# A change to a kernel

A Trainium2 kernel in raw Bass. Each change is traced through the code before it is run; then its result is given, and at the end why.

## The inputs

From the reference program:

~~~python
D_MODEL = 1024
BATCH = 1
SEQ = 256
DEPTH = 1
GRID_W = 64
HEAD_DIM = 64
NA_HEADS = 8
NA_KH_MAX = 8
NA_KW = 16
NA_WIDTH = NA_HEADS * HEAD_DIM
SWA_Q_HEADS = 8
SWA_KV_HEADS = 2
SWA_WINDOW = 128
SWA_BLOCK = 128
SWA_Q_WIDTH = SWA_Q_HEADS * HEAD_DIM
SWA_KV_WIDTH = SWA_KV_HEADS * HEAD_DIM
ROPE_THETA = 500000.0
ROPE_DIM = HEAD_DIM // 4
D_FF = 4 * D_MODEL
IN_WIDTH = 3 * NA_WIDTH + SWA_Q_WIDTH + 2 * SWA_KV_WIDTH + 2 * D_MODEL
IN_SPLITS = [
    NA_WIDTH,
    2 * NA_WIDTH,
    3 * NA_WIDTH,
    3 * NA_WIDTH + SWA_Q_WIDTH,
    3 * NA_WIDTH + SWA_Q_WIDTH + SWA_KV_WIDTH,
    3 * NA_WIDTH + SWA_Q_WIDTH + 2 * SWA_KV_WIDTH,
    3 * NA_WIDTH + SWA_Q_WIDTH + 2 * SWA_KV_WIDTH + D_MODEL,
]
DEEPNORM_ALPHA = (2.0 * DEPTH) ** 0.25
DEEPNORM_BETA = (8.0 * DEPTH) ** -0.25
LN_EPS = 1e-5
MASK_VALUE = -1e30
DEPTH_2 = 2
N_A = DEPTH_2 // 2
N_B = DEPTH_2 - N_A
POOL_WINDOWS = (2, 4, 8, 16)
N_POOL_GROUPS = len(POOL_WINDOWS)
N_KV_HEADS = 4
WINDOW = 128
def setup_inputs(seed=0):
    out = dict(first_inputs(seed))
    for name, value in second_inputs(seed + 1).items():
        if name != "x":
            out[name + "_2"] = value
    return out
def setup_inputs(seed=0):
    import zlib
    import numpy as np
    out = dict(_drawn_inputs(seed))
    spreads = {}
    factors = {'b_in': 6.442,
     'na_rpb': 8.0,
     'swa_sink': 8.0,
     'w_branch_swa': 2.695,
     'b_ff1': 3.956,
     'sinks_2': 3.289,
     'ffn_conv_b_2': 3.724}
    for name, (base, spread) in spreads.items():
        noise = np.random.default_rng([zlib.crc32(name.encode()), seed]).standard_normal(out[name].shape)
        drawn = base * np.exp(spread * noise) if base else spread * noise
        out[name] = __import__('jax').numpy.asarray(drawn.astype(out[name].dtype))
    for name, factor in factors.items():
        out[name] = (out[name] * factor).astype(out[name].dtype)
    return out
~~~

## The kernel

This version passes the check below. Parts that the changes do not touch are left out, as marked.

~~~python
from contextlib import ExitStack
import numpy as np
import concourse.bass as bass
from concourse import mybir
F32 = mybir.dt.float32
F32R = mybir.dt.float32r
I32 = mybir.dt.int32
ALU = mybir.AluOpType
ACT = mybir.ActivationFunctionType
AX_X = mybir.AxisListType.X
P = 128
T = 256
TT = T // P
D = 1024
DC = D // P
HD = 64
# ... lines 17 to 34 left out
RING = 3
U_QKV = 0
U_GATE = U_QKV + 9
U_BRANCH = U_GATE + 8
U_WOUT = U_BRANCH + 4
U_FF = U_WOUT + 4
PAIRS1 = F1 // (2 * P)
U_POOL = U_FF + 2 * PAIRS1
U_GLU0 = U_POOL + 1
PAIRS2 = F2 // (2 * P)
U_KV = U_GLU0 + 3 * PAIRS2
U_Q = U_KV + 2
U_WO = U_Q + 4
U_GLU1 = U_WO + 4
N_UNITS = U_GLU1 + 3 * PAIRS2
def output_tile_units():
    units = list(range(U_QKV, U_BRANCH)) + list(range(U_WOUT, U_FF))
    units += [U_FF] + [U_FF + 1 + 2 * j for j in range(PAIRS1 - 1)]
    for base in (U_GLU0, U_GLU1):
        units += [base, base + 1]
        units += [base + 2 + 3 * j + k for j in range(PAIRS2 - 1) for k in (0, 1)]
# ... lines 56 to 61 stand in the diff
X_LN0, X_O1, X_MIXED, X_LN1, X_POOL, X_FFN0, X_KV, X_Q, X_O2, X_FFN1 = range(10)
SWA_ORDER = [0, 4, 1, 5, 2, 6, 3, 7]
ORDER_2 = [0, 4, 1, 5, 2, 6, 3, 7, 8, 12, 9, 13, 10, 14, 11, 15]
PARAM_WIDTHS = [
    ("ln0_g", DC), ("ln0_b", DC), ("b_in", 34), ("b_out", DC), ("ln1_g", DC), ("ln1_b", DC),
    ("b_ff1", F1 // P), ("b_ff2", DC), ("ln2_g", DC), ("ln2_b", DC),
    ("mix_pre0", DC), ("mix_pre1", DC), ("mix_post0", DC), ("mix_post1", DC), ("pool_scale", DC),
    ("kv_g", DC), ("ffn_pre0", DC), ("ffn_pre1", DC), ("ffn_post0", DC), ("ffn_post1", DC),
    ("conv0", 16 * PAIRS2), ("conv1", 16 * PAIRS2), ("sink1", HEADS_SWA), ("sink2", HEADS_2),
# ... lines 71 to 76 left out
    at, out = 0, {}
# ... lines 78 to 88 left out
        self.eng, self.sem, self.n, self.offset = eng, sem, 0, 0
# ... lines 90 to 98 left out
class Straight:
# ... lines 100 to 103 left out
    def up(self, q):
        return q
    def pair(self, j):
        return j
class Looped:
# ... lines 109 to 114 left out
    def up(self, q):
        return q + self.ups * self.i
    def pair(self, j):
        return j + self.pairs * self.i
STRAIGHT = Straight()
GLU_ROUNDS = (PAIRS2 - 5) // 2
def build(nc, x, w_stream, params, consts, bands, rpb, positions, out):
    ctx = ExitStack()
    with ctx:
        def sb(name, shape, dt=F32):
            return ctx.enter_context(nc.sbuf_tensor(name, shape, dt))
        def sem(name):
            return ctx.enter_context(nc.semaphore(name))
# ... lines 128 to 138 left out
        neg_half = sb("neg_half", [P, TT])
# ... lines 140 to 146 left out
        raw = proj[:, 0:DC, :]
# ... lines 148 to 150 left out
        v_tok = sb("v_tok", [P, TT, HEADS_NA * HD])
        v_tok_swa = sb("v_tok_swa", [P, TT, P])
# ... lines 153 to 171 left out
        x_tok = gates[:, 0:8, :].rearrange("p (t c) n -> p t (c n)", t=TT)
        xn_tok = gates[:, 8:16, :].rearrange("p (t c) n -> p t (c n)", t=TT)
        h_tok = xn_tok
        out_tok = x_tok
        pos_i = probs[0][:, 0:T].bitcast(I32)
        tmp_rot = [gates[:, 12:14, :], gates[:, 14:16, :]]
        angle = [scores[0][:, 0:T], scores[0][:, T:2 * T], scores[1][:, 0:T], scores[1][:, T:2 * T]]
        v_tok2 = v_tok[:, :, 0:4 * HD]
        up = [ctx.enter_context(nc.psum_tensor(f"up{b}", [P, 2 * T], F32)) for b in range(RING)]
# ... lines 181 to 187 stand in the diff
        bias_landed = sem("bias_landed")
        w_landed = [sem(f"w_landed{s}") for s in range(RING)]
        w_hi_ready = sem("w_hi_ready")
        w_lo_ready = sem("w_lo_ready")
        unit_done = sem("unit_done")
        up_read = sem("up_read")
        x_hi_ready = sem("x_hi_ready")
        x_ready = sem("x_ready")
# ... lines 196 to 222 left out
        mean_done = sem("mean_done")
        mean_col = sem("mean_col")
        mean_off = sem("mean_off")
        normed_ready = sem("normed_ready")
        res_act_ready = sem("res_act_ready")
# ... lines 228 to 273 left out
        def twice(ap):
            return ap.unsqueeze(1).to_broadcast([P, 2, T])
# ... lines 276 to 295 left out
                return None
            return engine.tensor_tensor(total[:, 0, :], total[:, 0, :], total[:, 1, :], ALU.add)
        def add_squares(engine, e, chain, k, step):
            ins = add_group(engine, e, chain, sq[:, 0:2, :], sq, step, lambda gr: e.wait_ge(sq_ready, 4 * k + gr + 1))
            if ins is not None:
                ins.then_inc(sum_ready, 1)
        def mean_total(k):
            return rows[(k + 1) % 2][:, :].rearrange("p (t n) -> p t n", t=2)
        DOWN_BASE = {U_FF: 0, U_POOL: 3, U_GLU0: 6, U_GLU1: 9}
# ... lines 305 to 311 stand in the diff
                    sp.dma_start(par[:, :], params).then_inc(par_landed, 16)
            sp.dma_start(con[:, :], consts).then_inc(con_landed, 16)
            sp.dma_start(pos_i[:, :], positions.partition_broadcast(P)).then_inc(pos_landed, 16)
            for rr in range(2):
                first = GRID_ROWS - 3 - rr
                sp.dma_start(bias_na[rr * GRID_W:(rr + 1) * GRID_W, :, :],
                             rpb[:, :, first * GRID_W:(first + BIAS_ROWS) * GRID_W]).then_inc(bias_landed, 16)
            rounds = N_UNITS // RING - 1
            with sp.Fori(0, rounds) as i:
                for s in range(RING):
                    sp.wait_ge(w_lo_ready, s + 1 + RING * i)
                    sp.dma_start(w32[s][:, :], w_stream[bass.ds(RING + s + RING * i, 1), :, :].rearrange("a p n -> p (a n)"))\
                        .then_inc(w_landed[s], 16)
            for n in range(RING * (rounds + 1), N_UNITS):
                sp.wait_ge(w_lo_ready, n - RING + 1)
                sp.dma_start(w32[n % RING][:, :], w_stream[n]).then_inc(w_landed[n % RING], 16)
            for t in range(TT):
                sp.wait_ge(out_act_ready, t + 1)
                sp.wait_ge(out_dve_ready, t + 1)
                sp.dma_start(out[t * P:(t + 1) * P, :], out_tok[:, t, :]).then_inc(out_stored, 16)
            sp.wait_ge(out_stored, 16 * TT)
        @block.gpsimd
        def _(pool):
# ... lines 335 to 340 left out
            g.affine_select(out=ident[:, :], in_=ident[:, :], compare_op=ALU.not_equal, fill=1.0, base=0,
# ... lines 342 to 360 left out
            def add_residual(index):
                for gr in (1, 2):
                    pool.wait_ge(scaled_ready, 4 * index + gr + 1)
                    g.tensor_tensor(res[:, 2 * gr:2 * gr + 2, :], res[:, 2 * gr:2 * gr + 2, :],
                                    raw[:, 2 * gr:2 * gr + 2, :], ALU.add).then_inc(pool_added, 1)
            def add_values(k, wait_group):
                for step in range(1, 4):
                    ins = add_group(g, pool, chain, mean_total(k), raw, step, wait_group)
# ... lines 369 to 380 left out
            residual_plus_bias("b_out", X_LN0)
            for h in range(16):
                normalise(h, [(0, T), (T, 2 * T)])
            add_values(LN1, lambda gr: pool.wait_ge(up_read, UP_INDEX[U_WOUT + gr] + 1))
            inverse_root(LN1, var_ready)
            for c in range(DC):
                pool.wait_ge(normed_ready, c + 1)
                chain.link(g.tensor_scalar(res[:, c, :], raw[:, c, :], pcol("ln1_b", c), ALPHA, ALU.add, ALU.mult))
# ... lines 389 to 391 left out
            add_values(LN2, lambda gr: pool.wait_ge(raw_ready, gr + 1))
            inverse_root(LN2, var_ready)
            for c in range(4, DC):
                pool.wait_ge(normed_ready, DC + c + 1)
                g.tensor_scalar(res[:, c, :], raw[:, c, :], 1.0, pcol("ln2_b", c), ALU.mult, ALU.add)\
# ... lines 397 to 402 left out
            def glu_products(rounds):
# ... lines 404 to 410 left out
                with pool.Fori(0, (PAIRS2 - 1) // 2) as i:
# ... lines 412 to 425 left out
            glu_products(PAIRS2)
# ... lines 427 to 429 left out
        def _(act):
            chain = Chain(act, act_chain)
            a = nc.scalar
            def split(at, n):
                s = n % RING
                if n >= RING:
                    act.wait_ge(unit_done, at.unit(n - RING + 1))
# ... lines 437 to 444 left out
            def next_split(at, n):
                if n + RING < N_UNITS:
                    split(at, n + RING)
            split(STRAIGHT, 0)
            act.wait_ge(ln0_shift, 1)
            a.activation(xn_tok[:, 0, :], x_tok[:, 0, :], ACT.Identity, bias=stat[:, S_LN0, 4:5],
# ... lines 451 to 453 left out
            for c in range(DC):
                if c % 2 == 0:
                    act.wait_ge(ln0_turned, c // 2 + 1)
                a.activation(res[:, c, :], down[c // 2][:, (c % 2) * T:(c % 2 + 1) * T], ACT.Identity,
# ... lines 458 to 463 left out
            for n in range(U_QKV, U_GATE):
                act.wait_ge(unit_done, n + 1)
                for t in range(2):
                    ins = a.activation(proj[:, 2 * n + t, :], up[n % RING][:, t * T:(t + 1) * T], ACT.Identity,
                                       bias=pcol("b_in", 2 * n + t))
                ins.then_inc(up_read, 1)
# ... lines 470 to 481 left out
            def probs_out(h, width):
# ... lines 483 to 485 left out
                a.activation(probs_t[h % 2][:, 0:width], down[2][:, 0:width], ACT.Copy).then_inc(pt_ready, 1)
            def attention_out(h, fill, chunk):
                act.wait_ge(o_done, h + 1)
                bank = (down[3], aux)[chunk % 2]
# ... lines 490 to 495 left out
            for h in range(16):
                if h == 0:
                    act.wait_ge(small_ready, 1)
                if h % 2 == 1:
                    n = U_GATE + h // 2
                    act.wait_ge(unit_done, n + 1)
                    for t in range(2):
                        c = 2 * (n - U_GATE) + t
                        ins = a.activation(gates[:, c, :], up[n % RING][:, t * T:(t + 1) * T], ACT.Tanh,
                                           bias=half_gate_bias[:, c:c + 1], scale=0.5)
                    ins.then_inc(up_read, 1)
# ... lines 507 to 509 left out
                if h % 2 == 1:
                    next_split(STRAIGHT, U_GATE + h // 2)
# ... lines 512 to 514 left out
            for half in range(2):
                next_split(STRAIGHT, U_BRANCH + 2 * half)
                for gr in range(2 * half, 2 * half + 2):
                    act.wait_ge(mixed_ready, gr + 1)
                    a.activation(x_hi[X_MIXED % 2][:, 2 * gr:2 * gr + 2, :], raw[:, 2 * gr:2 * gr + 2, :], ACT.Copy,
                                 scale=0.5).then_inc(x_hi_ready, 1)
                next_split(STRAIGHT, U_BRANCH + 2 * half + 1)
            def squares_of_sum(k, index):
                for gr in range(4):
                    square(k, gr, raw[:, 2 * gr:2 * gr + 2, :], raw_ready, 4 * index + gr + 1)
            def squares_of_units(k, units):
                for gr in range(4):
                    if units == U_WO and gr < 3:
                        next_split(STRAIGHT, units + gr)
                    square(k, gr, raw[:, 2 * gr:2 * gr + 2, :], up_read, UP_INDEX[units + gr] + 1)
# ... lines 530 to 533 left out
            squares_of_units(LN1, U_WOUT)
            for c in range(DC):
                act.wait_ge(normed_ready, c + 1)
                a.activation(x_hi[X_LN1 % 2][:, c, :], raw[:, c, :], ACT.Identity, bias=pcol("ln1_b", c))\
                    .then_inc(x_hi_ready, 1)
            next_split(STRAIGHT, U_WOUT + 3)
            def relu_square(at, n, j):
                s = n % RING
                act.wait_ge(unit_done, at.unit(n + 1))
                if j:
                    act.wait_ge(mid_ready, at.pair(j))
                for t in range(2):
                    ins = a.activation(relu_v[:, t, :], up[s][:, t * T:(t + 1) * T], ACT.Relu,
                                       bias=pdyn("b_ff1", 2 * at.pair(j) + t))
                ins.then_inc(up_read, 1)
                act.wait_ge(up_read, at.up(UP_INDEX[n] + 1))
# ... lines 550 to 562 left out
            squares_of_sum(LN2, 0)
            act.wait_ge(stat_done, MIXPRE0)
            for c in range(DC):
                act.wait_ge(normed_ready, DC + c + 1)
                ins = a.activation(sq[:, c, :], raw[:, c, :], ACT.Square, bias=pcol("ln2_b", c))
                if c % 2:
                    ins.then_inc(sq_ready, 1)
                if c < 4:
                    a.activation(res[:, c, :], raw[:, c, :], ACT.Identity, bias=pcol("ln2_b", c))\
# ... lines 572 to 574 left out
            for half in range(2):
                act.wait_ge(res_turned, 2 * half + 1)
                a.activation(h_tok[:, 0, half * 2 * T:(half + 1) * 2 * T], down[half][:, :], ACT.Copy,
# ... lines 578 to 597 left out
            def glu_pair(at, base, layer, j):
                first = PAIRS2 * layer
                units = (base + 3 * j - 1, base + 3 * j) if j else (base, base + 1)
                for kind in range(2):
                    act.wait_ge(up_read, at.up(UP_INDEX[units[kind]] + 1))
# ... lines 603 to 613 left out
                if j < PAIRS2 - 1:
# ... lines 615 to 617 left out
                if j == PAIRS2 - 1:
                    next_split(at, units[1])
                if j:
                    next_split(at, base + 3 * j + 1)
            def glu(base, layer):
                next_split(STRAIGHT, base)
                glu_pair(STRAIGHT, base, layer, 0)
                glu_pair(STRAIGHT, base, layer, 1)
                glu_pair(STRAIGHT, base, layer, 2)
                with act.Fori(0, GLU_ROUNDS) as i:
                    at = Looped(i, 4, 2)
                    glu_pair(at, base, layer, 3)
                    glu_pair(at, base, layer, 4)
                for j in range(3 + 2 * GLU_ROUNDS, PAIRS2):
                    glu_pair(STRAIGHT, base, layer, j)
            fill(FFNPRE0, 0, [("ffn_pre0", X_FFN0)])
            glu(U_GLU0, 0)
            squares_of_sum(FFNPOST0, 2)
            next_split(STRAIGHT, U_GLU0 + 3 * PAIRS2 - 1)
# ... lines 637 to 660 left out
            for t in range(TT):
                act.wait_ge(out_turned, 2 * t + 1)
                a.activation(out_tok[:, t, 0:2 * T], down[2 * t][:, :], ACT.Copy).then_inc(out_act_ready, 1)
        @block.tensor
        def _(pe):
            m = nc.tensor.matmul
            def product(out_ap, w_cols, slot, xh, xl, first, last):
                m(out_ap, w_hi[slot][:, w_cols:w_cols + P], xl, start=first, stop=False, skip_group_check=True)
                m(out_ap, w_hi[slot][:, w_cols:w_cols + P], xh, start=False, stop=False, skip_group_check=True)
                return m(out_ap, w_lo[slot][:, w_cols:w_cols + P], xh, start=False, stop=last, skip_group_check=True)
            def tile(at, n, t, fill, chunks_from=None):
# ... lines 672 to 679 stand in the diff
                    ins = product(up[s][:, t * T:(t + 1) * T], c * UC + t * P, s, x_hi[fill % 2][:, c, :],
                                  x_lo[fill % 2][:, c, :], c == 0, c == DC - 1)
                if t == 1:
                    ins.then_inc(unit_done, 1)
# ... lines 684 to 691 stand in the diff
                    for w in (w_hi[s], w_lo[s]):
                        for t in range(2):
                            m(up[s][:, t * T:(t + 1) * T], w[:, c * UC + t * P:c * UC + (t + 1) * P],
                              x_hi[fill % 2][:, c, :], start=(c == 0 and t == 0 and w is w_hi[s]), stop=False,
                              skip_group_check=True)
                for c in range(DC):
                    pe.wait_ge(x_ready, DC * fill + c + 1)
                    for t in range(2):
                        ins = m(up[s][:, t * T:(t + 1) * T], w_hi[s][:, c * UC + t * P:c * UC + (t + 1) * P],
                                x_lo[fill % 2][:, c, :], start=False, stop=(c == DC - 1), skip_group_check=True)
                ins.then_inc(unit_done, 1)
# ... lines 703 to 705 left out
            def sum_unit(at, n, j, slots, first, last):
                s = n % RING
                pe.wait_ge(w_lo_ready, at.unit(n + 1))
                for o in range(DC):
                    for c in range(2):
                        ins = product(down[o // 2][:, (o % 2) * T:(o % 2 + 1) * T], c * D + o * P, s,
# ... lines 712 to 715 left out
                ins.then_inc(unit_done, 1)
            def statistics(k, with_mean):
# ... lines 718 to 720 left out
                for t in range(TT):
                    ins = m(aux[:, t:t + 1], sq[:, 0, t * P:(t + 1) * P], inv_d[:, :], start=(t == 0), stop=True,
                            skip_group_check=True)
                if with_mean:
                    pe.wait_ge(mean_ready, k + 1)
                    for t in range(TT):
                        ins = m(aux[:, 2 + t:3 + t], mean_total(k)[:, 0, t * P:(t + 1) * P], inv_d[:, :], start=False,
                                stop=True, skip_group_check=True)
                ins.then_inc(stat_done, 1)
            def spread_column(out_ap, k, col):
                for t in range(TT):
                    ins = m(out_ap[:, t * P:(t + 1) * P], stat[:, k, col + t:col + t + 1].to_broadcast([P, P]), ident[:, :],
                            start=True, stop=True, skip_group_check=True)
                return ins
# ... lines 735 to 741 stand in the diff
            pe.wait_ge(xn_ready, 2)
            for c in range(DC):
                for t in range(TT):
                    ins = nc.tensor.transpose(down[c // 2][:, (c % 2) * T + t * P:(c % 2) * T + (t + 1) * P],
                                              xn_tok[:, t, c * P:(c + 1) * P], ident[:, :])
                if c % 2:
                    ins.then_inc(ln0_turned, 1)
            for n in range(U_QKV, U_GATE):
                if n == 0:
# ... lines 751 to 756 stand in the diff
                for kc in range(TT):
                    col = (tl % 2) * T + kc * P
                    ins = nc.tensor.transpose(down[2 + tl // 2][:, col:col + P], proj[:, 8 + tl, kc * P:(kc + 1) * P],
                                              ident[:, :])
                if tl % 2:
                    ins.then_inc(v_turned, 1)
            pe.wait_ge(con_landed, 16)
            for tl in range(4):
                if tl == 0:
                    pe.wait_ge(up_read, 8)
                ins = m(down[tl // 2][:, (tl % 2) * T:(tl % 2 + 1) * T], ccol("perm1", 0, P), proj[:, 12 + tl, :],
# ... lines 768 to 770 left out
            pe.wait_ge(up_read, 9)
            m(aux[:, 0:T], ccol("perm1", 0, P), proj[:, 16, :], start=True, stop=True, skip_group_check=True)\
                .then_inc(rot_done, 1)
            for kc in range(TT):
                ins = nc.tensor.transpose(aux[:, T + kc * P:T + (kc + 1) * P], proj[:, 17, kc * P:(kc + 1) * P], ident[:, :])
            ins.then_inc(v_turned, 1)
            def score(h, q_tile, k_tile, half, plan):
                if h >= 2:
                    pe.wait_ge(s_ready, h - 1)
                rows_ = slice(half * HD, (half + 1) * HD)
                for k, (col, t, keys) in enumerate(plan):
                    ins = m(down[h % 2][:, col:col + keys], proj[rows_, q_tile, t * P:(t + 1) * P],
                            proj[rows_, k_tile, 0:keys], start=(k == 0), stop=True, skip_group_check=True)
                ins.then_inc(s_done, 1)
            def turn(h, plan):
# ... lines 786 to 788 left out
                for src, dst in plan:
                    ins = nc.tensor.transpose(down[2][:, dst:dst + P], probs[h % 2][:, src:src + P], ident[:, :])
                ins.then_inc(pt_done, 1)
            def attend(h, step, fill, half, v, plan):
                pe.wait_ge(pt_ready, h + 1)
                if half == 0 and step // 2 >= 2:
                    pe.wait_ge(x_ready, DC * fill + step // 2 - 1)
                bank = (down[3], aux)[(step // 2) % 2]
                for k, (kc, src, width, q0) in enumerate(plan):
                    ins = m(bank[half * HD:(half + 1) * HD, q0:q0 + width], v(kc), probs_t[h % 2][:, src:src + width],
# ... lines 799 to 801 left out
            full_turn = [(t * T + kc * P, kc * T + t * P) for kc in range(TT) for t in range(TT)]
            full_attend = [(kc, kc * T, T, 0) for kc in range(TT)]
# ... lines 804 to 812 left out
            def attend1(h):
                if h == 0:
                    pe.wait_ge(v_ready, 3)
                    pe.wait_ge(rot_read, 3)
                def v(kc):
                    if h < 8:
                        return v_tok[:, kc, h * HD:(h + 1) * HD]
                    return v_tok_swa[:, kc, (h % 2) * HD:(h % 2 + 1) * HD]
# ... lines 821 to 830 stand in the diff
                if h:
                    attend1(h - 1)
            attend1(15)
            for q in range(4):
                n = U_BRANCH + q
                s = n % RING
                pe.wait_ge(w_lo_ready, n + 1)
                branch = q % 2
                pe.wait_ge(x_ready, DC * X_O1 + 4 * branch + 4)
                for o in range(4):
# ... lines 841 to 843 left out
                    for c in range(4):
                        ins = product(down[b][:, (o % 2) * T:(o % 2 + 1) * T], c * 512 + o * P, s,
                                      x_hi[X_O1 % 2][:, 4 * branch + c, :], x_lo[X_O1 % 2][:, 4 * branch + c, :],
                                      c == 0 and o % 2 == 0, c == 3)
                ins.then_inc(unit_done, 1)
# ... lines 849 to 853 left out
            statistics(LN1, True)
            spread(LN1, True)
# ... lines 856 to 868 left out
            statistics(LN2, True)
            spread(LN2, True)
            for half in range(2):
                for t in range(TT):
                    for c in range(4):
                        if t == 0:
                            pe.wait_ge((res_act_ready, res_pool_ready)[half], c + 1)
                        ins = nc.tensor.transpose(down[2 * t + half][:, c * P:(c + 1) * P],
                                                  res[:, 4 * half + c, t * P:(t + 1) * P], ident[:, :])
# ... lines 878 to 880 left out
            pe.wait_ge(up_read, UP_INDEX[U_GLU0])
# ... lines 882 to 896 left out
            for gr in range(4):
                pe.wait_ge(x_ready, DC * X_POOL + 2 * gr + 2)
                for o in range(2):
                    for c in range(2):
                        ins = product(down[gr][:, o * T:(o + 1) * T], gr * 512 + c * 256 + o * P, n % RING,
# ... lines 902 to 905 left out
            ins.then_inc(unit_done, 1)
            statistics(MIXPOST0, False)
            spread(MIXPOST0, False)
            def glu(base, fill, k_pre, k_post):
                layer = (U_GLU0, U_GLU1).index(base)
                first_unit(base, fill)
                tile(STRAIGHT, base + 1, 0, fill)
                statistics(k_pre, False)
                tile(STRAIGHT, base + 1, 1, fill)
                spread(k_pre, False)
                def units(at, j):
                    unit(at, base + 3 * j - 1, fill)
                    unit(at, base + 3 * j, fill)
                    pe.wait_ge(mid_ready, PAIRS1 + PAIRS2 * layer + at.pair(j))
                    sum_unit(at, base + 3 * j + 1, j - 1, 2, j == 1, False)
                for j in range(1, 3):
                    units(STRAIGHT, j)
                with pe.Fori(0, (PAIRS2 - 3) // 2) as i:
# ... lines 924 to 926 left out
                pe.wait_ge(mid_ready, PAIRS1 + PAIRS2 * (layer + 1))
                sum_unit(STRAIGHT, base + 3 * PAIRS2 - 1, PAIRS2 - 1, 2, False, True)
                statistics(k_post, False)
                spread(k_post, False)
            glu(U_GLU0, X_FFN0, FFNPRE0, FFNPOST0)
# ... lines 932 to 936 left out
            def partners(n, first_tile):
                pe.wait_ge(up_read, UP_INDEX[n] + 1)
                for t in range(2):
                    ins = m(up[n % RING][:, t * T:(t + 1) * T], ccol("perm2", 0, P), proj[:, first_tile + t, :],
# ... lines 941 to 944 left out
            pe.wait_ge(up_read, UP_INDEX[U_KV + 1] + 1)
            for tl in range(2):
                for kc in range(TT):
                    ins = nc.tensor.transpose(down[2][:, tl * T + kc * P:tl * T + (kc + 1) * P],
# ... lines 949 to 957 left out
            def score2(h):
                if h % 4 == 0:
                    pe.wait_ge(rot_ready, 3 + 2 + h // 4)
                score(16 + h, 4 + h // 2, h // 8, h % 2, causal)
            def attend2(h):
                kv = 2 * (h // 8) + h % 2
                attend(16 + h, h, X_O2, h % 2, lambda kc: v_tok2[:, kc, kv * HD:(kv + 1) * HD], causal_attend)
            def out_chunk(u, c):
                n = U_WO + u
# ... lines 967 to 973 stand in the diff
                    ins = product(up[s][:, t * T:(t + 1) * T], c * UC + t * P, s, x_hi[X_O2 % 2][:, c, :],
                                  x_lo[X_O2 % 2][:, c, :], c == 0 and t == 0, c == DC - 1)
                if c == DC - 1:
                    ins.then_inc(unit_done, 1)
            out_left = [(u, c) for u in range(3) for c in range(DC)]
            def out_chunks(h, most):
                for _ in range(most):
                    ready = [(u, c) for u, c in out_left if 2 * c + 4 <= h and h >= (1, 6, 10)[u]
                             and (u, c - 1) not in out_left]
                    if ready:
                        out_left.remove(ready[0])
                        out_chunk(*ready[0])
# ... lines 986 to 997 stand in the diff
                    pe.wait_ge(v_ready, 4)
                if h >= 8 or h % 2:
                    out_chunks(h, OUT_MOST)
                turn(16 + h, causal_turn)
                if h:
                    attend2(h - 1)
            attend2(15)
            for u, c in out_left:
# ... lines 1006 to 1010 left out
            for t in range(TT):
                for q in range(2):
                    b = 2 * t + q
                    for c in range(4):
                        if t == 0 and c % 2 == 0:
                            wait_added(pe, 3, 2 * q + c // 2)
                        ins = nc.tensor.transpose(down[b][:, c * P:(c + 1) * P],
# ... lines 1018 to 1020 left out
        def _(dve):
            v = nc.vector
            chain = Chain(dve, dve_chain)
            def split(at, n):
                s = n % RING
                dve.wait_ge(w_hi_ready, at.unit(n + 1))
                v.tensor_tensor(w_lo[s][:, :], w32[s][:, :], w_hi[s][:, :].bitcast(F32), ALU.subtract)\
                    .then_inc(w_lo_ready, 1)
            def next_split(at, n):
                if n + RING < N_UNITS:
                    split(at, n + RING)
# ... lines 1032 to 1038 stand in the diff
            for t in range(TT):
                ins = v.bn_aggr(mv[:, t, :], stats6[:, t, :])
            chain.link(ins)
            v.tensor_scalar(stat[:, S_LN0, 0:2], mv[:, :, 1], LN_EPS, None, ALU.add).then_inc(ln0_var, 1)
            dve.wait_ge(ln0_rstd, 1)
            v.scalar_tensor_tensor(out=stat[:, S_LN0, 4:6], in0=mv[:, :, 0], scalar=-1.0, in1=stat[:, S_LN0, 2:4],
                                   op0=ALU.mult, op1=ALU.mult).then_inc(ln0_shift, 1)
            dve.wait_ge(ln0_shift, 1)
            v.tensor_scalar(xn_tok[:, 1, :], x_tok[:, 1, :], stat[:, S_LN0, 3:4], stat[:, S_LN0, 5:6], ALU.mult, ALU.add)\
                .then_inc(xn_ready, 1)
            split(STRAIGHT, 0)
            for c in range(DC):
# ... lines 1051 to 1053 left out
                v.tensor_tensor(x_lo[0][:, c, :], res[:, c, :], x_hi[0][:, c, :].bitcast(F32), ALU.subtract)\
# ... lines 1055 to 1063 left out
            chain.link(v.tensor_scalar(angle[1], angle[1], ROUND_MAGIC, None, ALU.subtract))
# ... lines 1065 to 1077 left out
            for n in range(U_QKV, U_GATE):
                if n < U_GATE - 1:
                    next_split(STRAIGHT, n)
            def values_out(r, bank, dst, tiles, col=0):
                dve.wait_ge(v_turned, r)
                src = bank[:, col:col + tiles * T].rearrange("p (a k c) -> p a k c", a=tiles, k=TT)
# ... lines 1084 to 1096 left out
            values_out(1, down[2], v_dst(v_tok, 0, 2), 2)
            values_out(2, down[3], v_dst(v_tok, 2, 2), 2)
            for r in range(1, 4):
                if r == 3:
                    values_out(3, aux, v_dst(v_tok_swa, 0, 1), 1, col=T)
                bank, tiles, count = ((down[0], 12, 2), (down[1], 14, 2), (aux, 16, 1))[r - 1]
                rotate(r, bank, tiles, count, ccol("cos1", 0, T), ccol("sin1", 0, T))
            next_split(STRAIGHT, U_GATE - 1)
            def scores_out(h, bias, spans, neg_sink, width):
# ... lines 1106 to 1108 left out
                dst, src = scores[h % 2][:, 0:width], down[h % 2][:, 0:width]
# ... lines 1110 to 1132 left out
            def attention_out(fill, chunk):
                dve.wait_ge(x_hi_ready, hi_count[fill] + chunk + 1)
                bank = (down[3], aux)[chunk % 2]
                v.tensor_tensor(x_lo[fill % 2][:, chunk, :], bank[:, 0:T], x_hi[fill % 2][:, chunk, :].bitcast(F32),
                                ALU.subtract).then_inc(x_ready, 1)
# ... lines 1138 to 1150 left out
            for h in range(16):
                if h + 2 < 16:
                    scores1(h + 2)
                if h % 2 == 0 and h >= 2:
                    attention_out(X_O1, h // 2 - 1)
                    next_split(STRAIGHT, U_GATE + h // 2 - 1)
                if h + 2 < 16:
                    denominators(h + 2, h + 2 >= 8)
            next_split(STRAIGHT, U_GATE + 7)
# ... lines 1160 to 1170 stand in the diff
                    v.tensor_tensor(raw[:, 2 * gr:2 * gr + 2, :], raw[:, 2 * gr:2 * gr + 2, :], pair_view(scores[q][:, :]),
                                    ALU.add).then_inc(mixed_ready, 1)
                for q in range(2):
                    gr = 2 * half + q
                    dve.wait_ge(x_hi_ready, hi_count[X_MIXED] + gr + 1)
                    v.scalar_tensor_tensor(out=x_lo[X_MIXED % 2][:, 2 * gr:2 * gr + 2, :],
                                           in0=raw[:, 2 * gr:2 * gr + 2, :], scalar=0.5,
                                           in1=x_hi[X_MIXED % 2][:, 2 * gr:2 * gr + 2, :].bitcast(F32),
                                           op0=ALU.mult, op1=ALU.subtract).then_inc(x_ready, 2)
                next_split(STRAIGHT, U_BRANCH + 2 * half + 1)
# ... lines 1181 to 1185 left out
                dve.wait_ge(stat_done, k + 1)
                v.tensor_scalar(stat[:, k, 0:2], aux[:, 0:2], RMS_EPS, None, ALU.add).then_inc(var_ready, 1)
                rows_out(k)
            def layer_norm(k, g_name):
                dve.wait_ge(stat_done, k + 1)
                v.tensor_copy(stat[:, k, 6:8], aux[:, 2:4]).then_inc(mean_col, 1)
                dve.wait_ge(mean_col, k + 1)
                chain.link(v.tensor_tensor(stat[:, k, 4:6], stat[:, k, 6:8], stat[:, k, 6:8], ALU.mult))
# ... lines 1194 to 1205 stand in the diff
                    yield c
            def square_sum(k):
                for step in range(1, 4):
                    add_squares(v, dve, chain, k, step)
            def post_scale(k, g_name, index):
                for c in range(DC):
                    ins = v.scalar_tensor_tensor(out=raw[:, c, :], in0=raw[:, c, :], scalar=pcol(g_name, c),
                                                 in1=rows[k % 2][:, 0:T], op0=ALU.mult, op1=ALU.mult)
                    if c % 2:
                        ins.then_inc(scaled_ready, 1)
                    if c in (1, DC - 1):
                        dve.wait_ge(scaled_ready, 4 * index + c // 2 + 1)
                        v.tensor_tensor(res[:, c - 1:c + 1, :], res[:, c - 1:c + 1, :], raw[:, c - 1:c + 1, :], ALU.add)\
                            .then_inc(dve_added, 1)
            def lower(fills):
                for name, which in fills:
                    for c in range(DC):
                        dve.wait_ge(x_hi_ready, hi_count[which] + c + 1)
                        v.scalar_tensor_tensor(out=x_lo[which % 2][:, c, :], in0=res[:, c, :], scalar=pcol(name, c),
                                               in1=x_hi[which % 2][:, c, :].bitcast(F32), op0=ALU.mult,
                                               op1=ALU.subtract).then_inc(x_ready, 1)
            for gr in range(4):
                n = U_WOUT + gr
                dve.wait_ge(unit_done, n + 1)
                dve.wait_ge(res_b_ready, 4)
                v.tensor_tensor(raw[:, 2 * gr:2 * gr + 2, :], pair_view(up[n % RING][:, :]),
                                res[:, 2 * gr:2 * gr + 2, :], ALU.add).then_inc(up_read, 1)
                if gr < 3:
                    next_split(STRAIGHT, n)
                if gr >= 2:
                    add_squares(v, dve, chain, LN1, gr - 1)
            add_squares(v, dve, chain, LN1, 3)
            def lower_ln1(c):
                dve.wait_ge(x_hi_ready, hi_ready(X_LN1, c))
                v.scalar_tensor_tensor(out=x_lo[X_LN1 % 2][:, c, :], in0=raw[:, c, :], scalar=pcol("ln1_b", c),
                                       in1=x_hi[X_LN1 % 2][:, c, :].bitcast(F32), op0=ALU.add, op1=ALU.subtract)\
                    .then_inc(x_ready, 1)
            for c in layer_norm(LN1, "ln1_g"):
# ... lines 1244 to 1248 left out
            def relu_square(at, n, j):
# ... lines 1250 to 1252 left out
                v.tensor_tensor(mid_lo[s][:, :, :], relu_v, mid_hi[s][:, :, :].bitcast(F32), ALU.subtract)\
# ... lines 1254 to 1268 left out
            def sums_out(base, n_last, how, k):
                for gr in range(4):
                    if gr < 3:
                        dve.wait_ge(down_done, DOWN_BASE[base] + gr + 1)
                    else:
                        dve.wait_ge(unit_done, n_last + 1)
# ... lines 1275 to 1279 left out
            sums_out(U_FF, U_FF + 2 * PAIRS1 - 1,
                     lambda gr: v.tensor_tensor(raw[:, 2 * gr:2 * gr + 2, :], pair_view(down[gr][:, :]),
                                                res[:, 2 * gr:2 * gr + 2, :], ALU.add), LN2)
            for c in layer_norm(LN2, "ln2_g"):
# ... lines 1284 to 1292 left out
            for half in range(2):
                dve.wait_ge(res_turned, 2 * half + 2)
                v.tensor_scalar(h_tok[:, 1, half * 2 * T:(half + 1) * 2 * T], down[2 + half][:, :],
                                stat[:, MIXPRE0, 3:4], None, ALU.mult).then_inc(h_dve_ready, 1)
            for c in range(DC):
                dve.wait_ge(x_hi_ready, hi_ready(X_POOL, c | 1))
                v.scalar_tensor_tensor(out=x_lo[X_POOL % 2][:, c, :], in0=diff[c // 2][:, (c % 2) * T:(c % 2 + 1) * T],
                                       scalar=pcol("mix_pre0", c), in1=x_hi[X_POOL % 2][:, c, :].bitcast(F32),
                                       op0=ALU.mult, op1=ALU.subtract).then_inc(x_ready, 1)
            next_split(STRAIGHT, U_FF + 2 * PAIRS1 - 1)
            def pool_scaled(gr):
                for c in (2 * gr, 2 * gr + 1):
                    ins = v.tensor_scalar(raw[:, c, :], down[gr][:, (c % 2) * T:(c % 2 + 1) * T],
# ... lines 1306 to 1312 left out
            def glu_pair(at, base, layer, j, k_pre):
                first = PAIRS2 * layer
                units = [base + (3 * j - 1 if j else 0), base + (3 * j if j else 1)]
                for kind in range(2):
                    n = units[kind]
                    dve.wait_ge(unit_done, at.unit(n + 1))
                    v.tensor_tensor(glu_u[kind][:, :, 2:T + 2], pair_view(up[n % RING][:, :]),
                                    twice(rows[k_pre % 2][:, 0:T]), ALU.mult).then_inc(up_read, 1)
                    if kind == 0 and j >= 2:
                        next_split(at, base + 3 * (j - 1) + 1)
# ... lines 1323 to 1326 left out
                    dve.wait_ge(up_read, at.up(UP_INDEX[n] + 1))
# ... lines 1328 to 1332 left out
                                                         in1=glu_c[kind][:, t, :], op0=ALU.mult, op1=ALU.add)
                        if tap:
                            chain.link(ins)
                    ins.then_inc((glu_ready, conv_ready)[kind], 1)
                if j < PAIRS2 - 1:
                    next_split(at, units[1])
                dve.wait_ge(mid_hi_ready, PAIRS1 + at.pair(first + j + 1))
                v.tensor_tensor(mid_lo[j % 2][:, :, :], glu_m, mid_hi[j % 2][:, :, :].bitcast(F32), ALU.subtract)\
# ... lines 1341 to 1347 stand in the diff
                for j in range(3):
                    glu_pair(STRAIGHT, base, layer, j, k_pre)
                with dve.Fori(0, GLU_ROUNDS) as i:
                    at = Looped(i, 4, 2)
                    chain.enter(i, 4)
                    glu_pair(at, base, layer, 3, k_pre)
                    glu_pair(at, base, layer, 4, k_pre)
                chain.leave(GLU_ROUNDS)
                for j in range(3 + 2 * GLU_ROUNDS, PAIRS2):
                    glu_pair(STRAIGHT, base, layer, j, k_pre)
                sums_out(base, base + 3 * PAIRS2 - 1,
                         lambda gr: v.tensor_copy(raw[:, 2 * gr:2 * gr + 2, :], pair_view(down[gr][:, :])), k_post)
                norm_rows(k_post)
# ... lines 1361 to 1366 stand in the diff
            def projected(n, tiles):
                dve.wait_ge(unit_done, n + 1)
                v.tensor_tensor(proj[:, tiles:tiles + 2, :], pair_view(up[n % RING][:, :]),
                                twice(rows[MIXPRE1 % 2][:, 0:T]), ALU.mult).then_inc(up_read, 1)
                dve.wait_ge(up_read, UP_INDEX[n] + 1)
            projected(U_KV, 0)
            projected(U_KV + 1, 2)
            next_split(STRAIGHT, U_KV + 1)
            projected(U_Q, 4)
            rotate(4, up[U_KV % RING], 0, 2, cos2[:, :], sin2[:, :])
            values_out(4, down[2], v_dst(v_tok2, 0, 2), 2)
            next_split(STRAIGHT, U_Q)
            projected(U_Q + 1, 6)
            rotate(5, up[U_Q % RING], 4, 2, cos2[:, :], sin2[:, :])
            rotate(6, up[(U_Q + 1) % RING], 6, 2, cos2[:, :], sin2[:, :])
# ... lines 1382 to 1388 left out
            for h in range(16):
# ... lines 1390 to 1393 left out
                if h in (4, 8):
                    rotate(6 + h // 4, up[(U_Q + 1 + h // 4) % RING], 6 + 2 * (h // 4), 2, cos2[:, :], sin2[:, :])
# ... lines 1396 to 1401 left out
            for gr in range(4):
                n = U_WO + gr
                dve.wait_ge(unit_done, n + 1)
                v.tensor_copy(raw[:, 2 * gr:2 * gr + 2, :], pair_view(up[n % RING][:, :])).then_inc(up_read, 1)
# ... lines 1406 to 1416 left out
            for t in range(TT):
                dve.wait_ge(out_turned, 2 * t + 2)
                v.tensor_copy(out_tok[:, t, 2 * T:4 * T], down[2 * t + 1][:, :]).then_inc(out_dve_ready, 1)
# ... lines 1420 to 1423 left out
def weight_stream(i):
# ... lines 1425 to 1440 left out
    for half in range(2):
        for w in (i["w_branch_na"][0], swa):
            units.append(w[:, half * 512:(half + 1) * 512].reshape(4, P, 512).transpose(1, 0, 2).reshape(P, UNIT))
# ... lines 1444 to 1455 left out
def parameters(i):
# ... lines 1457 to 1459 left out
    def conv(layer):
        rows = np.concatenate([i["ffn_conv_w_2"][layer], i["ffn_conv_b_2"][layer][None]])
        return rows.reshape(4, 2, PAIRS2, 2, P).transpose(4, 2, 1, 3, 0).reshape(P, 16 * PAIRS2)
# ... lines 1463 to 1475 left out
def shape_constants():
# ... lines 1477 to 1483 left out
    half = HD // 8
    inv1 = np.power(np.float32(500000.0), -(np.arange(0, 2 * half, 2, dtype=np.float32)) / np.float32(2 * half))
    ang = np.arange(T, dtype=np.float32)[None] * inv1.astype(np.float32)[d % half]
    ang = np.where(d < 2 * half, ang.astype(np.float32).reshape(P, T), np.float32(0)).astype(np.float64)
    partner1 = np.where(d < half, p + half, np.where(d < 2 * half, p - half, p))[:, 0]
# ... lines 1489 to 1491 left out
    table = {
# ... lines 1493 to 1495 left out
        "cos1": np.cos(ang), "sin1": np.sin(ang) * np.where(d < half, -1.0, 1.0),
# ... lines 1497 to 1531 left out
~~~

## The check

Each version is built for the chip and then run in the instruction-level simulator with its race detector on. The run must end, and the outputs must be finite and agree with the reference within bounds. A version can fail by a data race, a semaphore race, a deadlock, NaN or inf, wrong values, a read of memory that it has not written, or a refusal by the build. The simulator fills memory that was never written with NaN and refuses most reads of bytes that still belong to an earlier tile.

## Change 1, to the kernel above

~~~diff
--- before.py
+++ after.py
@@ -56,6 +56,9 @@
     units += list(range(U_KV, U_GLU1))
     return sorted(units)
 UP_INDEX = {n: q for q, n in enumerate(output_tile_units())}
+def reads_before(n):
+    return max([UP_INDEX[m] + 1 for m in UP_INDEX if m < n and m % RING == n % RING], default=0)
+GATES_PAUSE = (5, 10)
 OUT_MOST = 3
 LN1, LN2, MIXPRE0, MIXPOST0, FFNPRE0, FFNPOST0, MIXPRE1, MIXPOST1, FFNPRE1, FFNPOST1 = range(10)
 S_LN0 = 10
@@ -181,7 +184,8 @@
         aux = ctx.enter_context(nc.psum_tensor("aux", [P, 2 * T], F32))
         down = [ctx.enter_context(nc.psum_tensor(f"down{b}", [P, 2 * T], F32)) for b in range(4)]
         diff = [*up, aux]
-        x_landed = sem("x_landed")
+        mean_bank = {LN1: down[0], LN2: up[0]}
+        x_landed = [sem(f"x_landed{t}") for t in range(TT)]
         par_landed = sem("par_landed")
         con_landed = sem("con_landed")
         pos_landed = sem("pos_landed")
@@ -305,7 +309,7 @@
         @block.sync
         def _(sp):
             for t in range(TT):
-                sp.dma_start(x_tok[:, t, :], x[t * P:(t + 1) * P, :]).then_inc(x_landed, 16)
+                sp.dma_start(x_tok[:, t, :], x[t * P:(t + 1) * P, :]).then_inc(x_landed[t], 16)
             for n in range(RING):
                 sp.dma_start(w32[n][:, :], w_stream[n]).then_inc(w_landed[n], 16)
                 if n == 0:
@@ -672,8 +676,8 @@
                 s = n % RING
                 if t == 0:
                     pe.wait_ge(w_lo_ready, at.unit(n + 1))
-                    if UP_INDEX[n] >= 2:
-                        pe.wait_ge(up_read, at.up(UP_INDEX[n] - 1))
+                    if reads_before(n):
+                        pe.wait_ge(up_read, at.up(reads_before(n)))
                 for c in range(DC):
                     if chunks_from is not None and t == 0:
                         pe.wait_ge(x_ready, chunks_from + c + 1)
@@ -684,8 +688,8 @@
             def first_unit(n, fill):
                 s = n % RING
                 pe.wait_ge(w_lo_ready, n + 1)
-                if UP_INDEX[n] >= 2:
-                    pe.wait_ge(up_read, UP_INDEX[n] - 1)
+                if reads_before(n):
+                    pe.wait_ge(up_read, reads_before(n))
                 for c in range(DC):
                     if c % 2 == 0 or fill != X_MIXED:
                         pe.wait_ge(x_hi_ready, hi_ready(fill, c))
@@ -735,7 +739,7 @@
             def spread(k, with_mean):
                 if with_mean:
                     pe.wait_ge(mean_col, k + 1)
-                    spread_column(down[0], k, 6).then_inc(mean_done, 1)
+                    spread_column(mean_bank[k], k, 6).then_inc(mean_done, 1)
                 pe.wait_ge(rstd_ready, k + 1)
                 spread_column(aux, k, 2).then_inc(rows_done, 1)
             pe.wait_ge(const_ready, 1)
@@ -751,6 +755,9 @@
                     first_unit(n, X_LN0)
                 else:
                     unit(STRAIGHT, n, X_LN0)
+            def gate_tile(k):
+                tile(STRAIGHT, U_GATE + k // 2, k % 2, X_LN0)
+            gate_tile(0)
             pe.wait_ge(up_read, 6)
             pe.wait_ge(x_ready, DC)
             for tl in range(4):
@@ -821,10 +828,12 @@
                 attend(h, h, X_O1, h % 2, v, full_attend)
             score1(0)
             score1(1)
+            gate_tile(1)
             for h in range(16):
                 if h + 2 < 16:
                     score1(h + 2)
-                tile(STRAIGHT, U_GATE + h // 2, h % 2, X_LN0)
+                if h not in GATES_PAUSE:
+                    gate_tile(h + 2 - sum(h > pause for pause in GATES_PAUSE))
                 if h == 0:
                     pe.wait_ge(v_ready, 2)
                 turn(h, full_turn)
@@ -967,7 +976,7 @@
                 s = n % RING
                 if c == 0:
                     pe.wait_ge(w_lo_ready, n + 1)
-                    pe.wait_ge(up_read, UP_INDEX[n] - 2)
+                    pe.wait_ge(up_read, reads_before(n))
                     pe.wait_ge(rot_read, 6 + u)
                 pe.wait_ge(x_ready, DC * X_O2 + c + 1)
                 for t in range(2):
@@ -986,12 +995,14 @@
             score2(0)
             score2(1)
             for h in range(16):
-                if h + 2 < 16:
+                if h + 2 < 16 and h:
                     score2(h + 2)
                 if h % 2 == 0 and h < 8:
                     if h == 4:
                         pe.wait_ge(rot_read, 5)
                     tile(STRAIGHT, U_Q + 2 + h // 4, (h // 2) % 2, X_Q)
+                if h == 0:
+                    score2(h + 2)
                 if h in (4, 8):
                     partners(U_Q + 1 + h // 4, 6 + 2 * (h // 4))
                 if h == 0:
@@ -1032,7 +1043,7 @@
             stats6 = scores[0][:, 0:24].rearrange("p (t s) -> p t s", t=TT)
             mv = scores[0][:, 32:36].rearrange("p (t s) -> p t s", t=TT)
             for t in range(TT):
-                dve.wait_ge(x_landed, 16 * TT)
+                dve.wait_ge(x_landed[t], 16)
                 for q in range(2):
                     ins = v.bn_stats(stats6[:, t, 6 * q:6 * q + 6], x_tok[:, t, q * 512:(q + 1) * 512])
             chain.link(ins)
@@ -1160,11 +1171,14 @@
             attention_out(X_O1, 7)
             for half in range(2):
                 next_split(STRAIGHT, U_BRANCH + 2 * half)
-                dve.wait_ge(unit_done, U_BRANCH + 2 * half + 2)
+                dve.wait_ge(unit_done, U_BRANCH + 2 * half + 1)
                 for q in range(2):
                     gr = 2 * half + q
                     v.scalar_tensor_tensor(out=pair_view(scores[q][:, :]), in0=gates[:, 2 * gr:2 * gr + 2, :], scalar=1.0,
                                            in1=pair_view(down[q][:, :]), op0=ALU.add, op1=ALU.mult)
+                dve.wait_ge(unit_done, U_BRANCH + 2 * half + 2)
+                for q in range(2):
+                    gr = 2 * half + q
                     chain.link(v.scalar_tensor_tensor(out=raw[:, 2 * gr:2 * gr + 2, :],
                                                       in0=gates[:, DC + 2 * gr:DC + 2 * gr + 2, :], scalar=1.0,
                                                       in1=pair_view(down[2 + q][:, :]), op0=ALU.add, op1=ALU.mult))
@@ -1194,12 +1208,15 @@
                 chain.link(v.scalar_tensor_tensor(out=stat[:, k, 0:2], in0=stat[:, k, 4:6], scalar=-1.0,
                                                   in1=aux[:, 0:2], op0=ALU.mult, op1=ALU.add))
                 v.tensor_scalar(stat[:, k, 0:2], stat[:, k, 0:2], 0.0, LN_EPS, ALU.max, ALU.add).then_inc(var_ready, 1)
+                def take_mean_off(gr):
+                    v.tensor_tensor(raw[:, 2 * gr:2 * gr + 2, :], raw[:, 2 * gr:2 * gr + 2, :],
+                                    twice(mean_bank[k][:, 0:T]), ALU.subtract).then_inc(mean_off, 1)
                 dve.wait_ge(mean_done, k + 1)
-                for gr in range(4):
-                    v.tensor_tensor(raw[:, 2 * gr:2 * gr + 2, :], raw[:, 2 * gr:2 * gr + 2, :],
-                                    twice(down[0][:, 0:T]), ALU.subtract).then_inc(mean_off, 1)
+                take_mean_off(0)
                 rows_out(k)
                 for c in range(DC):
+                    if c % 2 == 0 and c // 2 < 3:
+                        take_mean_off(c // 2 + 1)
                     dve.wait_ge(mean_off, 4 * k + c // 2 + 1)
                     v.scalar_tensor_tensor(out=raw[:, c, :], in0=raw[:, c, :], scalar=pcol(g_name, c),
                                            in1=rows[k % 2][:, 0:T], op0=ALU.mult, op1=ALU.mult).then_inc(normed_ready, 1)
@@ -1341,7 +1358,6 @@
                     .then_inc(mid_ready, 1)
                 if j == PAIRS2 - 1:
                     next_split(at, units[1])
-                    next_split(at, base + 3 * j + 1)
             def glu(base, layer, k_pre, k_post):
                 next_split(STRAIGHT, base)
                 norm_rows(k_pre)
@@ -1361,6 +1377,7 @@
             glu(U_GLU0, 0, FFNPRE0, FFNPOST0)
             post_scale(FFNPOST0, "ffn_post0", 1)
             lower([("kv_g", X_KV), ("mix_pre1", X_Q)])
+            next_split(STRAIGHT, U_GLU0 + 3 * PAIRS2 - 2)
             next_split(STRAIGHT, U_GLU0 + 3 * PAIRS2 - 1)
             next_split(STRAIGHT, U_KV)
             norm_rows(MIXPRE1)
~~~

### Trace

1. Hunks in order.
- `reads_before(n)`: a helper over `UP_INDEX`; `GATES_PAUSE`: the values of h without a gate tile.
- `mean_bank`: LN2's mean moves to `up[0]`. `x_landed`: two semaphores; SP increments `x_landed[t]`.
- `tile`, `first_unit`, `out_chunk`: new `up_read` wait value. `spread`: writes `mean_bank[k]`.
- `gate_tile`: gate tiles issued earlier, none at h=5 and h=10.
- Second attention, h=0: tile of `U_Q + 2` before `score2(2)`.
- DVE: per-tile x wait; branch wait split in two; `take_mean_off` interleaved with normalising; one `next_split` moved out of `glu_pair`.

2. x loads. DVE waits `x_landed[t], 16` before each `bn_stats` of `x_tok[:, t, :]`. Each semaphore has one DMA, and 16 means all landed, as the Trainium skill's DMA page states. ACT reads tile 0 after `ln0_shift`, which follows the statistics of both tiles. Closed.

3. `reads_before` in QKV: n=3 gives 1 and n=8 gives 6, each the read of n-3 in the same bank. The old value was one larger, so this is weaker but exact. WOUT with U_QKV=0, U_GATE=9, U_BRANCH=17, U_WOUT=21: n=21 (bank 0) has m=15, count 16; n=22 has m=16, count 17; n=23 has m=14, count 15; n=24 has m=21, count 18. Branch units do not write `up`. Exact.

4. Do loop bodies keep a constant distance? In FF (U_FF=25), n=26 has m=23, index minus 2; n=28 has m=25, index minus 1; n=30 (bank 0) has m=24, index minus 3; n=32 onward gives minus 2. The loop bounds are in left-out lines, so n=30 may be a body instance whose later trip (n=36) asks one read too few. Unit order closes it: before 36 comes sum unit 35, before 34 comes sum unit 33. A sum unit consumes the mid data of the pair two back, made from the relu read of that pair's bank. So every read through index minus 2 is already complete, covering both the minus 3 and the minus 1. GLU: base+8 has m=base+5 and base+9 has m=base+6, both index minus 1, as before; the body starts at j=3, in the steady part.

5. GLU0 starts at `up` banks used by `diff`, whose reads do not increment `up_read`. PE waits `x_ready, DC * X_POOL + 2 * gr + 2` in the pool unit first; those DVE increments follow reading `diff` and `x_hi_ready`. Closed. GLU1's first units point at U_WO+1, +2, +3, read by DVE with `up_read`. For KV and Q: bank of U_Q+3 is that of U_Q, and `rot_read, 5` stands before it. U_Q+1 shares U_KV's bank, which rotate(4) reads. The old count, U_KV+1's read, precedes rotate(4) in DVE order, so it never protected that bank; the protecting wait would be in lines 949 to 957, left out and unaltered. The counts of the WO units that `out_chunk` issues equal the old ones (index minus 2).

6. Gate tiles by hand: `gate_tile(0)`, `gate_tile(1)`, then h=0..4 give 2..6, h=6..9 give 7..10, h=11..15 give 11..15. All sixteen appear once, in order. Unit 9+q ends at h = before, 1, 3, 6, 8, 11, 13, 15; ACT reads it at its h=2q+1, never sooner than PE can supply it.

7. Can early tiles deadlock? Tile 0 (unit 9) needs `w_lo_ready` 10 and `up_read` 7; DVE splits through unit 10 precede `values_out`. Tile 4 (h=2) needs `w_lo_ready` 12, from `next_split(U_GATE - 1)` before the head loop. Tile 6 (unit 12, h=4) needs `up_read` 10 (ACT h=1) and `w_lo_ready` 13: DVE h=2 runs `scores1(4)`, `attention_out` chunk 0, then the split. Chunk 0 needs `attend1(1)`, issued at PE h=2. The ACT placement is partly left out, but probs of head 4 need `denominators(4)`, which DVE issues after chunk 0, so ACT cannot put chunk 0 behind turn(4). Closed. Tile 8 (h=7) needs DVE h=4; tile 10 (h=9) DVE h=6; tile 12 (h=12) DVE h=8; tile 14 (h=14) DVE h=10. ACT's split of unit 15 needs `unit_done` 13, tile 7 at h=6. No cycle.

8. Data of the early tiles: `x_hi[0]`, `x_lo[0]` stay until X_MIXED, after the branch units of the first half; X_O1 uses slot 1. Tile 1's start clears bits of bank `up[0]`, not data, by the Trainium skill's PSUM page, and tile 0 is complete by then.

9. h=0 reorder: the tile of U_Q+2 needs its w_lo, split by `next_split(U_KV + 1)` before `projected(U_Q)`, and the read of U_KV+1. Neither depends on `score2(2)`.

10. Branch split. The first unit of a half is branch 0 and feeds `down[0]`, `down[1]`; the second feeds `down[2]`, `down[3]`, consistent with the four o tiles and the two DVE operands (the b line is left out). DVE reads banks 0 and 1 while PE may write 2 and 3: no shared bank. Both reads of banks 0 and 1 now precede every `mixed_ready` increment, so any such wait protects at least as much. `scores[q]` is read after a `chain.link` on a later instruction, as required. The gates are ordered by `x_hi_ready` of chunk 7, after ACT's last tanh.

11. `layer_norm`: take 0, `rows_out`, then takes 1, 2, 3 before c=0, 2, 4. Waits 4k+1..4k+4 at c=0, 2, 4, 6 are all issued beforehand. Later takes still read the mean bank after `normed_ready` has begun. LN1 in `down[0]`: the next writer is the first FF sum, which needs mid data made after the whole norm. LN2: transposes do write `down[0]` as soon as `res_act_ready` rises, but the mean is in `up[0]`.

12. `up[0]` at LN2: the last FF relu read of every bank precedes the last mid data, consumed by PE before `statistics`. The next writer is `diff[0]`, behind h values that need all normed chunks, hence all takes. Both spread matmuls have start=True on disjoint columns, and nothing accumulates. Closed.

13. Moved split: DVE order stays U_KV, U_KV+1, U_Q, U_Q+1. PE's U_KV needs only the first, kept in the pair. SP's load of U_Q+1 needs w_lo of U_KV; ACT's split of U_Q+2 follows U_KV's product anyway. For GLU1 the removed call had n+3 beyond `N_UNITS`, so it did nothing.

14. The riskiest access is the LN2 mean in `up[0]`, closed by the mid-data chain before and the h values after. The tightest wait is tile 6 at h=4, closed in step 7. Residual risk lies in left-out lines around rotations and the FF loop. The forecast is that the version passes.

Verdict before the run: it passes the check (chance of passing: 88 in 100).

### Result

The version passed the check.

## Why change 1 passed

A near version failed with a data race:

~~~text
PsumBankConflict: PSUM bank conflict (core 0): PE WRITE(down0) and the earlier DVE READ(down0) both use PSUM bank 4, partitions 0-31, and nothing orders them: the earlier instruction is DVE instruction #286 and engine PE is only synchronized with DVE instructions through #281.
Prior Instruction I-7225 : DVE TensorTensor out=[dt.float32@proj_set+1536:[[4608, 128], [1, 512]]] in=[dt.float32@proj_set+1536:[[4608, 128], [1, 512]], dt.float32@down0_set:[[512, 128], [0, 2], [1, 256]]] op=AluOpType.subtract  update:S[mean_off]++1
[cut]
~~~

From that version to this one:

~~~diff
--- before.py
+++ after.py
@@ -185,4 +185,5 @@
         down = [ctx.enter_context(nc.psum_tensor(f"down{b}", [P, 2 * T], F32)) for b in range(4)]
         diff = [*up, aux]
+        mean_bank = {LN1: down[0], LN2: up[0]}
         x_landed = [sem(f"x_landed{t}") for t in range(TT)]
         par_landed = sem("par_landed")
@@ -739,5 +740,5 @@
                 if with_mean:
                     pe.wait_ge(mean_col, k + 1)
-                    spread_column(down[0], k, 6).then_inc(mean_done, 1)
+                    spread_column(mean_bank[k], k, 6).then_inc(mean_done, 1)
                 pe.wait_ge(rstd_ready, k + 1)
                 spread_column(aux, k, 2).then_inc(rows_done, 1)
@@ -1210,5 +1211,5 @@
                 def take_mean_off(gr):
                     v.tensor_tensor(raw[:, 2 * gr:2 * gr + 2, :], raw[:, 2 * gr:2 * gr + 2, :],
-                                    twice(down[0][:, 0:T]), ALU.subtract).then_inc(mean_off, 1)
+                                    twice(mean_bank[k][:, 0:T]), ALU.subtract).then_inc(mean_off, 1)
                 dve.wait_ge(mean_done, k + 1)
                 take_mean_off(0)
~~~

The riskiest edit is the interleaving in `layer_norm`: `take_mean_off(c // 2 + 1)` now runs between the multiplies that raise `normed_ready`. At LN2, ACT writes `res` chunk c after `normed_ready, DC + c + 1`. PE, waiting on `res_act_ready, c + 1`, then transposes it into `down[2 * t + half]`, which is `down[0]` for t=0, half=0. Chunk 0 therefore releases a write of `down[0]` before takes 2 and 3 have read the mean.

The near version kept the LN2 mean there. Its message shows a subtract at offset 1536 = 6·256, that is chunks 6 and 7, take 3. If waits are not counted, #286 as take 3 makes #281 the multiply of c=0, exactly what chunk 0's chain orders. The PE write is likely the LN2 transpose. Before this change all four takes preceded every multiply, which protected the same bank.

`mean_bank = {LN1: down[0], LN2: up[0]}` moves only LN2. LN1 may stay, since its next `down[0]` writer needs mid data made after the full norm. The next `up[0]` writer, `diff[0]`, follows h values scaled by the MIXPRE0 statistics over all chunks.

The deciding rule is the message's: two engines' accesses to one PSUM bank and quadrant must be ordered. The Trainium skill's PSUM page agrees: overlap raises `PSUM_COLLISION`. Chip behaviour here: not run.

The trace in hindsight. Step 11 decided it: it names the LN2 transposes into `down[0]` rising with `res_act_ready` while later takes still read, which is the near version's fault, and step 12 closes the new bank. Recounted, the `reads_before` values, the gate-tile schedule and the split counts hold. Steps 4, 5, 7 and 12 rested partly on left-out lines: the FF loop, the waits near U_Q+1, part of ACT's head loop, and the `diff` writers. The pass settles those doubts for the simulator's ordering only.

To carry over. When reads of a PSUM bank are interleaved with instructions whose semaphore releases later chunks, trace that semaphore through the other engines to the bank's next writer, separately for each call of the shared helper.
